# A change to a kernel

A Trainium2 kernel in raw Bass. Each change is traced through the code before it is run; then its result is given, and at the end why.

## The inputs

From the reference program:

~~~python
D_MODEL = 1024
BATCH = 1
SEQ = 256
DEPTH = 2
N_MIXERS = 2
MLA_HEADS = 8
MLA_Q_RANK = 384
MLA_KV_RANK = 256
MLA_NOPE_DIM = 128
MLA_ROPE_DIM = 64
MLA_V_DIM = 128
ROPE_THETA = 10000.0
MOBA_HEADS = 8
MOBA_HEAD_DIM = D_MODEL // MOBA_HEADS
MOBA_BLOCK = 256
MOBA_TOP_K = 3
REL_BUCKETS = 32
REL_MAX_DISTANCE = 1024
D_FF = 4 * D_MODEL
Q_BLOCK = 128
RMS_EPS = 1e-6
N_MLA_LAYERS = (DEPTH + 1) // 2
N_MOBA_LAYERS = DEPTH // 2
DEPTH_2 = 1
GRID_W = 64
CTX_LEN = 256
EPS = 1e-6
NA_HEADS = 8
HEAD_DIM = 64
NA_WIDTH = NA_HEADS * HEAD_DIM
NA_ROWS = 8
NA_COLS = 16
SSD_HEADS = 8
SSD_HEAD_DIM = 64
SSD_WIDTH = SSD_HEADS * SSD_HEAD_DIM
SSD_GROUPS = 2
SSD_STATE = 128
SSD_CONV = 3
SSD_CHUNK = 128
GN = SSD_GROUPS * SSD_STATE
XBC_WIDTH = SSD_WIDTH + 2 * GN
MIX_WIDTH = NA_WIDTH + SSD_WIDTH
IN_WIDTH = 3 * NA_WIDTH + SSD_WIDTH + XBC_WIDTH + 2 * SSD_HEADS
D_FF_2 = 2816
FFN_CONV = 3
_drawn_inputs = setup_inputs
def setup_inputs(seed=0):
    out = dict(first_inputs(seed))
    for name, value in second_inputs(seed + 1).items():
        if name != "x":
            out[name + "_2"] = value
    return out
def setup_inputs(seed=0):
    import zlib
    import numpy as np
    out = dict(_drawn_inputs(seed))
    spreads = {}
    factors = {'mla_q_a_norm': 5.154,
     'mla_kv_a_norm': 3.461,
     'mla_q_nope_norm': 5.835,
     'mla_q_rope_norm': 8.0,
     'mla_k_nope_norm': 7.248,
     'mla_k_rope_norm': 8.0,
     'moba_q_norm': 8.0,
     'moba_k_norm': 8.0,
     'ctx_2': 5.284,
     'ada_b_2': 4.563,
     'norm1_w_2': 3.671,
     'rpb_2': 8.0,
     'ssd_conv_b_2': 57.518,
     'a_log_2': 3.469,
     'ssd_d_2': 64.0,
     'ssd_norm_w_2': 5.502,
     'norm2_w_2': 3.37,
     'ffn_conv_b_2': 35.345}
    for name, (base, spread) in spreads.items():
        noise = np.random.default_rng([zlib.crc32(name.encode()), seed]).standard_normal(out[name].shape)
        drawn = base * np.exp(spread * noise) if base else spread * noise
        out[name] = __import__('jax').numpy.asarray(drawn.astype(out[name].dtype))
    for name, factor in factors.items():
        out[name] = (out[name] * factor).astype(out[name].dtype)
    return out
~~~

## The kernel

This version passes the check below. Parts that the changes do not touch are left out, as marked.

~~~python
import math
from contextlib import ExitStack
import numpy as np
import concourse.bass as bass
from concourse import mybir
F32 = mybir.dt.float32
F32R = mybir.dt.float32r
I32 = mybir.dt.int32
ALU = mybir.AluOpType
ACT = mybir.ActivationFunctionType
AX = mybir.AxisListType
P = 128
T = 256
D = 1024
KD = D // P
EPS = 1e-6
H = 8
QR, KVR, NOPE, ROPE, VD = 384, 256, 128, 64, 128
FF = 4096
BUCKETS = 32
NA = 512
NST = 128
FF2 = 2816
KF2 = FF2 // P
NEG = -1e30
SLOT = 2048
MAGIC = 12582912.0
COLS = dict(attn_norm=16, mlp_norm=16, c_norm=5, q_nope=1, k_nope=1, moba_q=1, moba_k=1, norm1=8, norm2=8,
            ada_cols=32, conv_w=24, conv_b=8, fconv_w=3 * KF2, fconv_b=KF2, ssd_norm=4, c=8, c_ctx=8)
ROWS = dict(q_rope=ROPE, k_rope=ROPE, table=BUCKETS * H, dt_bias=16, a_log=16, ssd_d=8)
CONSTS = dict(ident=128, upto=256, since=256, after=128, before=128, ones=128, causal=384, grid=128, inv_freq=32,
              thresholds=32)
def starts(sizes):
    at, out = 0, {}
    for name, n in sizes.items():
        out[name] = at
        at += n
    out[None] = at
    return out
CA, RA, KA = starts(COLS), starts(ROWS), starts(CONSTS)
GEMMS = [("mla_in", 4, 4, 2), ("mla_uq", 4, 8, 1), ("mla_ukv", 2, 8, 1), ("mla_o", 4, 4, 2), ("mlp0", 32, 16, 1),
# ... lines 42 to 44 left out
def alternate(steps):
    seq = [(0, 0), (0, 1), (1, 0)]
    for s in range(1, steps):
        seq += [(0, s + 1)] if s + 1 < steps else []
        seq.append((1, s))
    return seq
SMALL = [("h0", 4), ("cT", 3), ("kpe", 1), ("qn", 4), ("kn", 4), ("qp", 2), ("att0", 24), ("m0", 4), ("d0", 4),
# ... lines 52 to 86 left out
MLPS = {"mlp0": "d0", "mlp1": "d1", "glu": "d2"}
GC, GU, RELEASED, SU = plan()
ROOTS = [(0, 2), (2, 8), (8, 56), (0, 2), (0, 2), (8, 40), (0, 2), (0, 2), (0, 2), (0, 2), (0, 2), (0, 2)]
HI0 = dict(h0=0, cT=4, m0=7, h1=11, m1=15, hc=19, hx=23, yT=27, m2=29)
LO = dict(h0=4, m0=8, h1=28, m1=32, hc=52, hx=56, m2=60)
LO0 = dict(mlp0=8, mlp1=32, glu=60)
HID0 = dict(mlp0=0, mlp1=16, glu=32)
def causal_order():
    seq = [("S", 0), ("S", 1)]
    for h in range(H):
        seq.append(("P", h))
        if h + 2 < H:
            seq.append(("S", h + 2))
        seq.append(("O", h))
    return seq, {x: n for n, x in enumerate(seq)}
# ... lines 102 to 116 left out
def spread(ap, at, n):
    dims = [list(x) for x in ap.ap]
    dims.insert(1 + at, [0, n])
    return bass.AP(ap.tensor, ap.offset, dims)
def program(nc, weights, x_in, ctx_in, cols_in, rows_in, consts_in, select_in, pos_col_in, pos_row_in, rpb_in, gates_dram,
            final_dram, out):
    with ExitStack() as stack:
        def sbuf(name, shape, dt=F32):
            return stack.enter_context(nc.sbuf_tensor(name, shape, dt))
        def sem(name):
            return stack.enter_context(nc.semaphore(name))
# ... lines 128 to 134 left out
        arena = sbuf("arena", [P, 14336])
# ... lines 136 to 138 left out
        stat = sbuf("stat", [P, 384])
        half = sbuf("half", [P, 48])
        posc = sbuf("posc", [P, 2], I32)
        posr = sbuf("posr", [P, T], I32)
# ... lines 143 to 146 left out
        ps = [stack.enter_context(nc.psum_tensor(f"bank{i}", [P, 512], F32)) for i in range(8)]
        def col(name, a=0, n=None):
            n = COLS[name] - a if n is None else n
            return cols[:, CA[name] + a:CA[name] + a + n]
        def row(name, a=0, n=None):
            n = ROWS[name] - a if n is None else n
            return rows[:, RA[name] + a:RA[name] + a + n]
        def const(name, a=0, n=None):
            n = CONSTS[name] - a if n is None else n
            return consts[:, KA[name] + a:KA[name] + a + n]
        def view(buf, at, *shape):
            n = int(np.prod(shape))
            flat = buf[:, at:at + n]
            if len(shape) == 1:
                return flat
            names = "abcd"[:len(shape)]
            return flat.rearrange(f"p ({' '.join(names)}) -> p {' '.join(names)}", **dict(zip(names, shape)))
# ... lines 164 to 188 left out
        BT = view(arena, 8192, 2, 2 * T)
        CT = view(arena, 9216, 2, T)
        xsr = view(arena, 9728, 2, NA)
        cxsr = view(arena, 10752, 2, NA)
        Bcr = view(arena, 11776, 2, 2, P)
        cbm = view(arena, 12288, 2, 768)
        cum = arena[0:16, 13824:14336]
        tmp = lambda k: arena[:, 12288 + 64 * k:12352 + 64 * k]
        E = view(arena, 6144, 2, 768)
        Wm = view(arena, 2048, 2, 768)
        select = arena[0:16, 0:2048]
        xsT = view(work, 4096, 4, 2 * T)
        xw = view(work, 2048, 2, 2, NA)
        yrow = view(work, 4096, 2, NA)
        h0T = view(work, 5120, 2, NA)
        gact = view(arena, 1024, 2, T)
        prod_t = view(arena, 2048, 2, T)
        final = arena[:, 8192:8192 + D]
        def above(b):
            return bias[:, 3456:3840] if b % 2 else arena[:, 12032:12416]
        def t5_term(b, h):
            at = 8192 + 384 * (5 * (b % 2) + h - 3)
            return arena[:, at:at + 384]
        def act_pair(which, k, a, n):
            return tuple(acts[:, which, p, k * T + a:k * T + a + n] for p in range(2))
        x_in_sb = sem("x_loaded")
        ctx_in_sb = sem("ctx_loaded")
        params_in = sem("params_loaded")
        select_in_sb = sem("select_loaded")
        rpb_loaded = sem("rpb_loaded")
        w_loaded = [sem(f"w_loaded{i}") for i in range(2)]
        hi_ready, lo_ready = sem("w_hi_ready"), sem("w_lo_ready")
        gemm_ready, down_used = sem("gemm_ready"), sem("chunk_used")
        out_hi, hidden_hi, glu_taps = sem("head_out_hi_ready"), sem("hidden_hi_ready"), sem("glu_outer_taps")
        act_hi, act_lo = sem("activation_hi_ready"), sem("activation_lo_ready")
        final_in, gates_in = sem("final_loaded"), sem("gates_loaded")
        t5_start, t5_above, t5_terms = sem("t5_started"), sem("t5_above"), sem("t5_terms")
        gemm_free = [sem(f"gemm_free{i}") for i in range(4)]
        small_ready = sem("small_ready")
        small_free = [sem(f"small_free{i}") for i in range(4)]
        dve_step, act_step, pool_step = sem("dve_step"), sem("act_step"), sem("pool_step")
        normed = sem("rows_normed")
        latents_normed, heads_normed = sem("latents_normed"), sem("heads_normed")
        sq_ready, sq_used = sem("squares_ready"), sem("squares_used")
        angles, rotations = sem("angles_ready"), sem("rotations_ready")
        max_ready, exp_done, probs_ready = sem("max_ready"), sem("exp_done"), sem("probs_ready")
        silu_c = sem("silu_c")
        ada_in = [sem(f"ada_in{i}") for i in range(2)]
        ada_used = sem("ada_used")
        means_ready, roots_ready, half_set = sem("means_ready"), sem("roots_ready"), sem("half_set")
        conv_mid, conv_act = sem("conv_centre"), sem("conv_activated")
        sp_abs, sp_exp, sp_u, sp_ln = (sem("softplus_" + n) for n in ("abs", "exp", "one_plus", "ln"))
        a_exp, dA_ready, ecum_ready = sem("a_exp"), sem("dA_ready"), sem("exp_cum")
        later_exp, xw_ready, seg_exp = sem("later_exp"), sem("xw_ready"), sem("seg_exp")
        w_mat, y_used, nqk_ready = sem("mask_matrix_ready"), sem("mask_matrix_used"), sem("nqk_rotated")
        glu_mid, glu_act = sem("glu_centre"), sem("glu_activated")
        out_ready, stored = sem("out_ready"), sem("stored")
        def gbank(u):
            return ps[u % 4]
        def sbank(u):
            return ps[4 + u % 4]
        def gemm_out(eng, u, i=None):
            eng.wait_ge(gemm_ready, u + 1 if i is None else 4 * i + (u + 1))
        def gemm_gone(eng, u):
            eng.wait_ge(gemm_free[u % 4], u // 4 + 1)
        def small_out(eng, u):
            eng.wait_ge(small_ready, u + 1)
        def small_gone(eng, u):
            eng.wait_ge(small_free[u % 4], u // 4 + 1)
        class Steps:
            def __init__(self, eng, semaphore):
                self.eng, self.sem, self.n, self.turn = eng, semaphore, 0, 0
            def step(self, ins):
                ins.then_inc(self.sem, 1)
                self.n += 1
            def settle(self):
                self.eng.wait_ge(self.sem, self.n + self.turn)
            def enter(self, i, per, first=0):
                self.turn, self.per, self.before = per * i - per * first if first else per * i, per, self.n
            def leave(self, turns):
                assert self.n == self.before + self.per
                self.turn, self.n = 0, self.before + self.per * turns
        seq_c, unit_c = causal_order()
        seq_w, unit_w = window_order()
        def released(eng, c, i=None, per=0):
            kind, value = RELEASED[c]
            semaphore = {"gemm": gemm_ready, "down": down_used, "small": small_ready}[kind]
            eng.wait_ge(semaphore, value if i is None else per * i + value)
        def chunk_width(c):
            for name, n, _, _ in GEMMS:
                j = c - GC[name]
                if 0 <= j < n:
                    key = name if name != "glu" else "glu_down" if alternate(22)[j][0] else "glu_up"
                    return weights[key].shape[2]
        CHUNKS = GC["glu"] + 44
        def quarters_of(n):
            return att[:, 2048 + 512 * n:2560 + 512 * n].rearrange("p (a b) -> p a b", a=4)
        def tokens_of(which, part_, k, t):
            return acts[:, which, part_, :].rearrange("p (k n) -> p k n", n=T)[:, k:k + 4, t * P:(t + 1) * P]
        block = stack.enter_context(nc.Block())
        @block.sync
        def _(sp):
            sp.dma_start(x[:, :, :], x_in).then_inc(x_in_sb, 16)
            def load(name, j, i=None, pitch=0):
                c = GC[name] + j
                is_down, at = alternate(22)[j] if name == "glu" else (0, j)
                w = weights[{0: "glu_up", 1: "glu_down"}[is_down] if name == "glu" else name]
                if c >= 2:
                    sp.wait_ge(lo_ready, c - 1 if i is None else pitch * i + (c - 1))
                src = w[at] if i is None else w[pitch * i + at]
                sp.dma_start(raw[:, c % 2, 0:w.shape[2]], src).then_inc(w_loaded[c % 2], 16)
            def load_all(name):
                for j in range(weights[name].shape[0]):
                    load(name, j)
            def load_loop(name, a, pitch, turns):
                with sp.Fori(0, turns) as i:
                    for j in range(pitch):
                        load(name, a + j, i, pitch)
            def load_mlp(name, turns):
                for j in range(3):
                    load(name, j)
                load_loop(name, 3, 8, turns)
                for j in range(3 + 8 * turns, weights[name].shape[0]):
                    load(name, j)
            for name in ("mla_in", "mla_uq", "mla_ukv", "mla_o"):
                load_all(name)
            load_mlp("mlp0", 3)
            load_loop("qkv", 0, 4, 3)
            load_all("moba_o")
            sp.wait_ge(gemm_ready, GU["mlp1"])
            sp.dma_start(ctx, ctx_in).then_inc(ctx_in_sb, 16)
            load_mlp("mlp1", 3)
            sp.wait_ge(ada_used, 24)
            sp.dma_start(bias[:, :], rpb_in).then_inc(rpb_loaded, 16)
            for name in ("dt", "xs", "bc", "q", "k", "z", "v"):
                load_all(name)
            load("out", 0)
            load("out", 1)
            small_out(sp, SU["nk"] + 1)
            sp.dma_start(select, select_in).then_inc(select_in_sb, 16)
            load("out", 2)
            load("out", 3)
            for j in range(2):
                load("glu", j)
            sp.wait_ge(gemm_ready, GU["out"])
            sp.dma_start(final, final_dram).then_inc(final_in, 16)
            load("glu", 2)
            with sp.Fori(0, 5) as i:
                for j in range(8):
                    c = GC["glu"] + 3 + j
                    w = weights["glu_up" if (j % 2 == 0) else "glu_down"]
                    sp.wait_ge(lo_ready, 8 * i + (c - 1))
                    sp.dma_start(raw[:, c % 2, 0:w.shape[2]], w[4 * i + (2 + j // 2 if j % 2 == 0 else 1 + j // 2)])\
                        .then_inc(w_loaded[c % 2], 16)
            load("glu", 43)
            for t in range(2):
                sp.wait_ge(out_ready, t + 1)
                sp.dma_start(out[:, t, :], xn[:, t, :]).then_inc(stored, 16)
            sp.wait_ge(stored, 32)
        @block.gpsimd
        def _(pool):
            pool.memset(half[:, :], -0.5).then_inc(half_set, 1)
            pool.wait_ge(half_set, 1)
            def roots(first, last):
                for n in range(first, last):
                    a, b = ROOTS[n]
                    pool.wait_ge(means_ready, n + 1)
                    pool.tensor_tensor(stat[:, a:b], stat[:, a:b], half[:, 0:b - a], ALU.pow).then_inc(roots_ready, 1)
            roots(0, 4)
            pool.wait_ge(t5_start, 1)
            def add_terms(b, i=None):
                pool.wait_ge(t5_terms, b if i is None else 2 * i + b)
                for h in range(3, H):
                    acc = bias[:, 384 * h:384 * (h + 1)]
                    pool.tensor_tensor(acc, acc, t5_term(b, h), ALU.add).then_inc(pool_step, 1)
            with pool.Fori(0, (BUCKETS - 2) // 2) as i:
                add_terms(1, i)
                pool.wait_ge(pool_step, 10 * i + 5)
                add_terms(2, i)
                pool.wait_ge(pool_step, 10 * i + 10)
            add_terms(BUCKETS - 1)
            pool.wait_ge(pool_step, 5 * (BUCKETS - 1))
            roots(4, 6)
            pool.wait_ge(small_ready, SU["att1"] + 24)
            for j in range(2):
                pool.dma_start(bias[:, 2048 * j:2048 * j + 2048], weights["ada"][j]).then_inc(ada_in[j], 16)
            roots(6, 8)
            with pool.Fori(1, 12) as i:
                for u in range(2):
                    pool.wait_ge(ada_used, 2 * i + (u - 1))
                    pool.dma_start(bias[:, 2048 * u:2048 * u + 2048], weights["ada"][2 * i + u])\
                        .then_inc(ada_in[u], 16)
            roots(8, len(ROOTS))
        @block.tensor
        def _(pe):
            def small_start(u):
                if u >= 4:
                    pe.wait_ge(small_free[u % 4], u // 4)
            def gemm_start(u, i=None):
                if u >= 4:
                    pe.wait_ge(gemm_free[u % 4], u // 4 if i is None else i + u // 4)
            def weights_in(c, i=None, pitch=0):
                pe.wait_ge(lo_ready, c + 1 if i is None else pitch * i + (c + 1))
            def slot(c, kts, width):
                return tuple(split[:, c % 2, p, 0:kts * width].rearrange("p (k n) -> p k n", k=kts) for p in range(2))
            def product(out_, a, b, first, last):
                pe.matmul(out_, a[0], b[0], start=first, stop=False)
                pe.matmul(out_, a[0], b[1], start=False, stop=False)
                return pe.matmul(out_, a[1], b[0], start=False, stop=last)
            def flip(u, pieces):
                small_start(u)
                for at, src in pieces:
                    k, m = src.shape[0], src.shape[1]
                    ins = pe.transpose(sbank(u)[0:m, at:at + k], src, ident[0:k, 0:k])
                ins.then_inc(small_ready, 1)
            def rows_to_cols(name, count):
                for t in range(2):
                    pe.wait_ge(normed, count + t + 1)
                    for half in range(2):
                        flip(SU[name] + 2 * t + half,
                             [(P * f, xn[:, t, (4 * half + f) * P:(4 * half + f + 1) * P]) for f in range(4)])
            def rows_units(c, u, kts, width, piece, lhs, group=1, i=None, pitch=0):
                pieces = range(0, width, piece)
                for g in range(group):
                    weights_in(c + g, i, pitch)
                    w = slot(c + g, kts, width)
                    for m, a in enumerate(pieces):
                        for t in range(len(lhs)):
                            n = u + len(lhs) * m + t
                            if g == 0:
                                gemm_start(n, i)
# ... lines 420 to 427 left out
            def rows_gemm(name, chunks, kts, width, piece, lhs, group=1):
                per = len(lhs) * (width // piece)
                for j in range(0, chunks, group):
                    rows_units(GC[name] + j, GU[name] + per * (j // group), kts, width, piece, lhs, group)
            def rows_of(which, kts=0):
                return [lambda k, t=t: act_pair(which, kts + k, t * P, P) for t in range(2)]
            def cols_unit(c, u, feats, which, i=None, pitch=0, start_=True):
                w = slot(c, KD, 256)
                gemm_start(u, i)
                for n, (f, wh) in enumerate(zip(feats, which)):
                    for k in range(KD):
                        ins = product(gbank(u)[:, n * T:(n + 1) * T], tuple(p[:, k, f * P:(f + 1) * P] for p in w),
                                      act_pair(wh, k, 0, T), k == 0, k == KD - 1)
                ins.then_inc(gemm_ready, 1)
# ... lines 442 to 444 left out
                def up(n, s, i=None):
                    weights_in(c0 + n, i, 8)
                    cols_unit(c0 + n, u0 + s, (0, 1), (0, 0), i)
# ... lines 448 to 473 left out
            def causal_attention(name, scores, value, count):
                for kind, h in seq_c:
                    u = SU[name] + unit_c[(kind, h)]
                    if kind == "S":
                        small_start(u)
                        scores(u, h)
                    elif kind == "P":
                        pe.wait_ge(probs_ready, count + h + 1)
                        pr = att[:, 1024 + 512 * (h % 2):1024 + 512 * (h % 2) + 384]
                        flip(u, [(0, pr[:, 256:384]), (P, pr[:, 0:128]), (2 * P, pr[:, 128:256])])
                    else:
                        small_gone(pe, SU[name] + unit_c[("P", h)])
                        small_start(u)
                        pt = att[:, 2048 + 1024 * (h % 2):2048 + 1024 * (h % 2) + 384]
                        pe.matmul(sbank(u)[:, 0:T], value(0, h), pt[:, 0:T], start=True, stop=False)
                        pe.matmul(sbank(u)[:, P:T], value(1, h), pt[:, T:384], start=False, stop=True)\
                            .then_inc(small_ready, 1)
# ... lines 491 to 516 left out
            def scores0(u, h):
                a = 64 * (h % 2)
                b = sbank(u)
                pe.matmul(b[:, 0:T], qnT[:, h, P:T], knT[:, h, :], start=True, stop=False)
                pe.matmul(b[:, 0:T], qpT[a:a + 64, h // 2, P:T], kpT[a:a + 64, :], start=False, stop=True)
                pe.matmul(b[:, T:384], qnT[:, h, 0:P], knT[:, h, 0:P], start=True, stop=False)
                pe.matmul(b[:, T:384], qpT[a:a + 64, h // 2, 0:P], kpT[a:a + 64, 0:P], start=False, stop=True)\
                    .then_inc(small_ready, 1)
# ... lines 525 to 542 left out
            def scores1(u, h):
                b = sbank(u)
                pe.matmul(b[:, 0:T], q1T[:, h, P:T], k1T[:, h, :], start=True, stop=True)
                pe.matmul(b[:, T:384], q1T[:, h, 0:P], k1T[:, h, 0:P], start=True, stop=True)\
                    .then_inc(small_ready, 1)
# ... lines 548 to 571 left out
            for t in range(2):
                for half in range(2):
                    flip(SU["hc"] + 2 * t + half,
                         [(P * f, ctx[:, t, (4 * half + f) * P:(4 * half + f + 1) * P]) for f in range(4)])
            rows_to_cols("hx", 10)
            pe.wait_ge(act_lo, LO["hx"])
# ... lines 578 to 693 left out
            def segment(h):
                u = SU["seg"] + h
                small_start(u)
                for d in range(2):
                    ins = pe.matmul(sbank(u)[:, d * T:(d + 1) * T], select[:, (8 * d + h) * P:(8 * d + h + 1) * P],
                                    cum[:, d * T:(d + 1) * T], start=True, stop=True)
                ins.then_inc(small_ready, 1)
# ... lines 701 to 741 left out
        def _(act):
# ... lines 743 to 746 left out
            def copy(out_, in_, scale=None):
                if scale is None:
                    return act.activation(out_, in_, ACT.Copy)
                return act.activation(out_, in_, ACT.Copy, scale=scale)
            def split_hi(c, i=None, pitch=0):
                loads = 16 * (c // 2 + 1)
                act.wait_ge(w_loaded[c % 2], loads if i is None else 8 * pitch * i + loads)
                n = chunk_width(c)
                copy(split[:, c % 2, 0, 0:n], raw[:, c % 2, 0:n]).then_inc(hi_ready, 1)
            def used(c, i=None, pitch=0):
                per = {"gemm": 4, "down": pitch // 2}.get(RELEASED[c][0], 0)
                released(act, c, i, per)
                if c + 2 < CHUNKS:
                    split_hi(c + 2, i, pitch)
            def empty(u, dst, n=512, scale=None, a=0):
                gemm_out(act, u)
                src = gbank(u)[:, a:a + n]
                copy(dst, src, scale).then_inc(gemm_free[u % 4], 1)
            def small_empty(u, dst, n=512, scale=None):
                small_out(act, u)
                copy(dst, sbank(u)[:, 0:n], scale).then_inc(small_free[u % 4], 1)
            def pair(buf, n):
                return buf[:, 2 * n:2 * n + 2, 0:T]
            def halves(u, n=2, m=T):
                return sbank(u)[:, 0:n * m].rearrange("p (a b) -> p a b", a=n)
            def pair_empty(u, dst, scale=None):
                small_out(act, u)
                copy(dst, halves(u), scale).then_inc(small_free[u % 4], 1)
            def cols_hi(name, which=0):
                for n in range(4):
                    small_gone(act, SU[name] + n)
                    copy(tokens_of(which, 0, 4 * (n % 2), n // 2), quarters_of(n)).then_inc(act_hi, 1)
            def mlp(name, steps, turns, hidden, beside=None):
                c0, seq = GC[name], alternate(steps)
                def chunk(n, i=None):
                    used(c0 + n, i, 8)
                    if not seq[n][0]:
                        hidden(seq[n][1], i)
                    if beside:
                        beside(n, i)
# ... lines 787 to 815 left out
                for m in range(8):
                    u, t, p = GU[name] + m, m % 2, m // 2
                    if m % per == 0:
                        used(GC[name] + m // per)
                    gemm_out(act, u)
                    if n >= 2:
                        act.wait_ge(sq_used, n - 1)
                    w = 192 if each == 192 else NOPE
                    src = gbank(u)[:, 0:2 * each].rearrange("p (a b) -> p a b", a=2)[:, :, 0:w]
                    sq = att[:, 512 * (n % 2):512 * (n % 2) + 2 * w].rearrange("p (a b) -> p a b", a=2)
                    act.activation(sq, src, ACT.Square).then_inc(sq_ready, 1)
                    copy(dst[:, t, 2 * each * p:2 * each * (p + 1)], gbank(u)[:, 0:2 * each])\
                        .then_inc(gemm_free[u % 4], 1)
                    n += 1
            small_empty(SU["kpe"], kpT, T)
            for n in range(4):
                pair_empty(SU["qn"] + n, pair(qnT, n), col("q_nope"))
            for n in range(4):
                pair_empty(SU["kn"] + n, pair(knT, n), col("k_nope"))
            for n in range(2):
                pair_empty(SU["qp"] + n, pair(qpT, n))
            def causal_attention(name, count):
                def probabilities(h):
                    b = h % 2
                    act.wait_ge(max_ready, count + h + 1)
                    for tile, a, n in ((1, 0, 256), (0, 256, 128)):
                        ins = act.activation(att[:, 1024 + 512 * b + a:1024 + 512 * b + a + n],
                                             att[:, 512 * b + a:512 * b + a + n], ACT.Exp,
                                             bias=stat[:, 56 + 2 * b + tile:57 + 2 * b + tile],
                                             accum_out=stat[:, 60 + 2 * b + tile:61 + 2 * b + tile])
                    ins.then_inc(exp_done, 1)
                def transposed(h):
                    u = SU[name] + unit_c[("P", h)]
                    small_empty(u, att[:, 2048 + 1024 * (h % 2):2048 + 1024 * (h % 2) + 384], 384)
                def head_out(h):
                    u = SU[name] + unit_c[("O", h)]
                    small_out(act, u)
                    copy(acts[:, 1, 0, h * T:(h + 1) * T], sbank(u)[:, 0:T]).then_inc(out_hi, 1)
                for h in range(H + 2):
                    if h < H:
                        probabilities(h)
                    if 1 <= h <= H:
                        transposed(h - 1)
                    if h >= 2:
                        head_out(h - 2)
            causal_attention("att0", 0)
            def all_used(name, n):
                for j in range(n):
                    used(GC[name] + j)
            def t5_terms_of(b, i=None):
                if b == 0:
                    return
                k = 0 if i is None else i
                act.wait_ge(t5_above, 8 * k + b)
                if b > 2:
                    act.wait_ge(pool_step, 40 * k + 5 * (b - 2))
                for h in range(3, H):
                    ins = copy(t5_term(b, h), above(b), deltas[:, bass.ds(8 * H * k + (H * b + h), 1)])
                ins.then_inc(t5_terms, 1)
            def square_relu(name, beside=None):
                def hidden(s, i=None):
                    u = GU[name] + s
                    act.activation(relu_t[:, s % 2, :], gbank(u)[:, :], ACT.Relu).then_inc(gemm_free[u % 4], 1)
                    act.wait_ge(gemm_free[u % 4], u // 4 + 1 if i is None else i + (u // 4 + 1))
                    act.activation(acts[:, 1, 0, 512 * (s % 2):512 * (s % 2) + 512], relu_t[:, s % 2, :], ACT.Square)\
                        .then_inc(hidden_hi, 1)
                mlp(name, 16, 3, hidden, beside)
            all_used("mla_o", 4)
            cols_hi("m0")
            square_relu("mlp0", t5_terms_of)
            cols_hi("h1")
            c0, u0 = GC["qkv"], GU["qkv"]
            with act.Fori(0, 2) as i:
                for j in range(4):
                    used(c0 + j, i, 4)
                    for m in range(j - 1, j + 1) if j % 2 else ():
                        u = u0 + m
                        gemm_out(act, u, i)
                        act.wait_ge(sq_used, 4 * i + (15 + m))
                        act.activation(att[:, 512 * (m % 2):512 * (m % 2) + 512], gbank(u)[:, :], ACT.Square)\
                            .then_inc(sq_ready, 1)
                        copy(qkv[:, m % 2, bass.ds(i * 1024 + 512 * (m // 2), 512)], gbank(u)[:, :])\
                            .then_inc(gemm_free[u % 4], 1)
            for j in range(4):
                used(c0 + 8 + j)
                for m in range(j - 1, j + 1) if j % 2 else ():
                    empty(u0 + 8 + m, qkv[:, m % 2, 2048 + 512 * (m // 2):2560 + 512 * (m // 2)])
            for n in range(4):
                pair_empty(SU["q1"] + n, pair(q1T, n), col("moba_q"))
            for n in range(4):
                pair_empty(SU["k1"] + n, pair(k1T, n), col("moba_k"))
            causal_attention("att1", H)
            all_used("moba_o", 4)
            cols_hi("m1")
            square_relu("mlp1")
            cols_hi("hc", 1)
            cols_hi("hx")
            used(GC["dt"])
            act.wait_ge(sp_abs, 1)
            act.activation(tmp(2), tmp(1), ACT.Exp, scale=-1.0).then_inc(sp_exp, 1)
            act.activation(stat[:, 80:96], row("a_log"), ACT.Exp).then_inc(a_exp, 1)
            act.wait_ge(sp_u, 1)
            act.activation(tmp(4), tmp(3), ACT.Ln).then_inc(sp_ln, 1)
            conv_units = [(GU["xs"] + f, xsT[:, f, :], 512) for f in range(4)] \
                + [(GU["bc"] + g, BT[:, g, :], 512) for g in range(2)] \
                + [(GU["bc"] + 2 + g, CT[:, g, :], 256) for g in range(2)]
            for j in range(4):
                used(GC["xs"] + j)
                for n in (2 * j, 2 * j + 1):
                    u, y, m = conv_units[n]
                    gemm_out(act, u)
                    act.activation(y, gbank(u)[:, 0:m], ACT.Identity, scale=col("conv_w", 3 * n + 1, 1),
                                   bias=col("conv_b", n, 1)).then_inc(conv_mid, 1)
                for n in (2 * j, 2 * j + 1):
                    u, y, m = conv_units[n]
                    gemm_gone(act, u)
                    act.activation(y, y, ACT.Silu).then_inc(conv_act, 1)
            all_used("q", 2)
            for j in range(2):
                used(GC["k"] + j)
# ... lines 936 to 961 left out
            def pair_out(p):
                gemm_out(act, GU["na_o"] + p)
                copy(acts[:, 1, 0, p * T:(p + 1) * T], gbank(GU["na_o"] + p)[:, 0:T]).then_inc(out_hi, 1)
# ... lines 965 to 993 left out
            def glu(s, i=None):
                u, b, k = GU["glu"] + s, s % 2, 0 if i is None else i
                w = cols[:, bass.ds(12 * k + (CA["fconv_w"] + 3 * s + 1), 1)]
                bb = cols[:, bass.ds(4 * k + (CA["fconv_b"] + s), 1)]
                act.activation(gact[:, b, :], gbank(u)[:, 0:T], ACT.Identity, scale=w, bias=bb).then_inc(glu_mid, 1)
                act.wait_ge(glu_taps, 4 * k + (s + 1))
                act.activation(gact[:, b, :], gact[:, b, :], ACT.Silu).then_inc(glu_act, 1)
                act.wait_ge(gemm_free[u % 4], u // 4 + 1 + k)
                copy(acts[:, 1, 0, 512 * b:512 * b + T], prod_t[:, b, :]).then_inc(hidden_hi, 1)
            mlp("glu", 22, 4, glu)
        @block.vector
        def _(v):
# ... lines 1006 to 1008 left out
            def inverse_rms(at, widths):
                a = at
                for n, width in widths:
                    ins = v.tensor_scalar(stat[:, a:a + n], stat[:, a:a + n], 1.0 / width, EPS, ALU.mult, ALU.add)
                    a += n
                    if (n, width) != widths[-1] or a - at != sum(w[0] for w in widths):
                        step(ins)
                ins.then_inc(means_ready, 1)
                roots.append((at, a))
                assert roots[-1] == ROOTS[len(roots) - 1]
                v.wait_ge(roots_ready, len(roots))
            def sum_squares(src, junk, at):
                step(v.tensor_tensor_reduce(out=junk, in0=src, in1=src, scale=1.0, scalar=0.0, op0=ALU.mult,
                                            op1=ALU.add, accum_out=stat[:, at:at + 1]))
            def norm_rows(src, dst, junk):
                for t in range(2):
                    sum_squares(src[:, t, :], junk[:, t, :], t)
                settle()
                inverse_rms(0, [(2, D)])
                for t in range(2):
                    v.tensor_scalar(dst[:, t, :], src[:, t, :], stat[:, t:t + 1], None, ALU.mult).then_inc(normed, 1)
            def quarters(u):
                return sbank(u)[:, :].rearrange("p (a b) -> p a b", a=4)
            def split_lo(c, i=None, pitch=0):
                v.wait_ge(hi_ready, c + 1 if i is None else pitch * i + (c + 1))
                n = chunk_width(c)
                v.tensor_tensor(split[:, c % 2, 1, 0:n], raw[:, c % 2, 0:n], split[:, c % 2, 0, 0:n].bitcast(F32),
                                ALU.subtract).then_inc(lo_ready, 1)
            def used(c, i=None, pitch=0):
                if c + 2 < CHUNKS:
                    split_lo(c + 2, i, pitch)
            def all_used(name, n):
                for j in range(n):
                    used(GC[name] + j)
# ... lines 1043 to 1063 left out
            def scaled_lo(name, n, k0, tiles, gain, hi):
                u = SU[name] + n
                v.wait_ge(act_hi, hi)
                for a in range(tiles):
                    at = (k0 + a) * T
                    ins = v.scalar_tensor_tensor(acts[:, 1, 1, at:at + T], sbank(u)[:, a * T:(a + 1) * T],
                                                 gain[:, a:a + 1], acts[:, 1, 0, at:at + T].bitcast(F32),
                                                 ALU.mult, ALU.subtract)
                    if a < tiles - 1:
                        step(ins)
                ins.then_inc(small_free[u % 4], 1)
            def add_units(units, ns, small=False, gate=None):
                free, bank = (small_free, sbank) if small else (gemm_free, gbank)
                for n in ns:
                    u, half, t = units + n, n // 2, n % 2
                    dst = x[:, t, 512 * half:512 * (half + 1)]
                    (small_out if small else gemm_out)(v, u)
                    if gate is None:
                        v.tensor_tensor(dst, bank(u)[:, :], dst, ALU.add).then_inc(free[u % 4], 1)
                    else:
                        tm = att[:, 512 * n:512 * (n + 1)]
                        v.tensor_tensor(tm, bank(u)[:, :], gates[:, gate, 512 * half:512 * (half + 1)], ALU.mult)\
                            .then_inc(free[u % 4], 1)
                for n in ns:
                    (small_gone if small else gemm_gone)(v, units + n)
                if gate is not None:
                    for n in ns:
                        half, t = n // 2, n % 2
                        dst = x[:, t, 512 * half:512 * (half + 1)]
                        step(v.tensor_tensor(dst, dst, att[:, 512 * n:512 * (n + 1)], ALU.add))
                    settle()
            def project_to_x(name, gate=None):
                for j in range(4):
                    used(GC[name] + j)
                    if j % 2:
                        add_units(GU[name], (j - 1, j), gate=gate)
            def mlp(name, steps, turns, per, hidden, beside=None, peel=0):
                c0, seq = GC[name], alternate(steps)
                def chunk(n, i=None):
                    used(c0 + n, i, 8)
                    if not seq[n][0]:
                        hidden(seq[n][1], i)
                    if beside:
                        beside(n, i)
# ... lines 1108 to 1221 left out
            def causal_attention(name, scale, bias_of, count):
                def logits(h):
                    b = h % 2
                    u = SU[name] + unit_c[("S", h)]
                    small_out(v, u)
                    lg = att[:, 512 * b:512 * b + 384]
                    v.scalar_tensor_tensor(lg, sbank(u)[:, 0:384], scale, bias_of(h), ALU.mult, ALU.add)\
                        .then_inc(small_free[u % 4], 1)
                    small_gone(v, u)
                    step(v.tensor_reduce(stat[:, 57 + 2 * b:58 + 2 * b], lg[:, 0:256], AX.X, ALU.max, negate=True))
                    v.tensor_reduce(stat[:, 56 + 2 * b:57 + 2 * b], lg[:, 256:384], AX.X, ALU.max, negate=True)\
                        .then_inc(max_ready, 1)
                def normalise(h):
                    b = h % 2
                    v.wait_ge(exp_done, count + h + 1)
                    step(v.reciprocal(stat[:, 64 + 2 * b:66 + 2 * b], stat[:, 60 + 2 * b:62 + 2 * b]))
                    settle()
                    pr = att[:, 1024 + 512 * b:1024 + 512 * b + 384]
                    step(v.tensor_scalar(pr[:, 0:256], pr[:, 0:256], stat[:, 65 + 2 * b:66 + 2 * b], None, ALU.mult))
                    v.tensor_scalar(pr[:, 256:384], pr[:, 256:384], stat[:, 64 + 2 * b:65 + 2 * b], None, ALU.mult)\
                        .then_inc(probs_ready, 1)
                def head_lo(h):
                    u = SU[name] + unit_c[("O", h)]
                    v.wait_ge(out_hi, count + h + 1)
                    v.tensor_tensor(acts[:, 1, 1, h * T:(h + 1) * T], sbank(u)[:, 0:T],
                                    acts[:, 1, 0, h * T:(h + 1) * T].bitcast(F32), ALU.subtract)\
                        .then_inc(small_free[u % 4], 1)
                for h in range(H + 2):
                    if h < H:
                        logits(h)
                    if 1 <= h <= H:
                        normalise(h - 1)
                    if h >= 2:
                        head_lo(h - 2)
# ... lines 1256 to 1259 left out
            def square_relu(name):
                def hidden(s, i=None):
                    u, b = GU[name] + s, s % 2
                    v.wait_ge(gemm_free[u % 4], u // 4 + 1 if i is None else i + (u // 4 + 1))
                    step(v.tensor_tensor(square_t[:, b, :], relu_t[:, b, :], relu_t[:, b, :], ALU.mult))
                    settle()
                    v.wait_ge(hidden_hi, HID0[name] + s + 1 if i is None else 4 * i + (HID0[name] + s + 1))
                    v.tensor_tensor(acts[:, 1, 1, 512 * b:512 * b + 512], square_t[:, b, :],
                                    acts[:, 1, 0, 512 * b:512 * b + 512].bitcast(F32), ALU.subtract)\
                        .then_inc(act_lo, 1)
                return hidden
            table = row("table")
            step(v.tensor_scalar(dist[:, 0:256], posr[:, :], -1.0, posf[:, 1:2], ALU.mult, ALU.add))
            step(v.tensor_scalar(dist[:, 256:384], posr[:, 0:P], -1.0, posf[:, 0:1], ALU.mult, ALU.add))
            step(v.tensor_tensor(deltas[:, H:], table[:, H:], table[:, 0:-H], ALU.subtract))
            for h in range(H):
                ins = v.tensor_scalar(bias[:, 384 * h:384 * h + 384], const("causal"), table[:, h:h + 1], None, ALU.add)
                if h < H - 1:
                    step(ins)
            ins.then_inc(t5_start, 1)
            v.wait_ge(t5_start, 1)
            def bucket_step(b, i=None):
                if b == 0:
                    return
                k = 0 if i is None else i
                settle()
                if b > 2:
                    v.wait_ge(t5_terms, 8 * k + (b - 2))
                v.tensor_scalar(above(b), dist, const("thresholds")[:, bass.ds(8 * k + b, 1)], None, ALU.is_ge)\
                    .then_inc(t5_above, 1)
                v.wait_ge(t5_above, 8 * k + b)
                for h in range(3):
                    acc = bias[:, 384 * h:384 * h + 384]
                    step(v.scalar_tensor_tensor(acc, above(b), deltas[:, bass.ds(8 * H * k + (H * b + h), 1)], acc,
                                                ALU.mult, ALU.add))
            mlp("mlp0", 16, 3, 28, square_relu("mlp0"), bucket_step)
            add_units(SU["d0"], range(4), small=True)
            norm_rows(x, xn, xn)
            cols_out("h1", col("attn_norm", 8, 8))
            with v.Fori(0, 2) as i:
                for j in range(4):
                    used(GC["qkv"] + j, i, 4)
                    for m in range(j - 1, j + 1) if j % 2 else ():
                        v.wait_ge(sq_ready, 4 * i + (17 + m))
                        sq = att[:, 512 * (m % 2):512 * (m % 2) + 512].rearrange("p (a b) -> p a b", a=4)
                        v.tensor_reduce(stat[:, bass.ds(8 * i + (8 + 16 * (m % 2) + 4 * (m // 2)), 4)], sq, AX.X,
                                        ALU.add).then_inc(sq_used, 1)
            for j in range(8, 12):
                used(GC["qkv"] + j)
            v.wait_ge(sq_used, 24)
            inverse_rms(8, [(32, P)])
            for u in range(12):
                gemm_gone(v, GU["qkv"] + u)
            for t in range(2):
                qk = qkv[:, t, 0:2 * D].rearrange("p (h d) -> p h d", d=P)
                ins = v.tensor_tensor(qk, qk, spread(stat[:, 8 + 16 * t:24 + 16 * t], 1, P), ALU.mult)
                if t:
                    ins.then_inc(heads_normed, 1)
                else:
                    step(ins)
            v.wait_ge(pool_step, 5 * (BUCKETS - 1))
            causal_attention("att1", 1.0 / math.sqrt(P), lambda h: bias[:, 384 * h:384 * h + 384], H)
            project_to_x("moba_o")
            norm_rows(x, xn, xn)
            cols_out("m1", col("mlp_norm", 8, 8))
            v.wait_ge(ctx_in_sb, 16)
            norm_rows(ctx, ctx, xn)
            v.wait_ge(silu_c, 1)
            def ada_half(n, i=None):
                if not 3 <= n < 3 + 24:
                    return
                k = 0 if i is None else i
                chunk, half_ = (n - 3) // 2, (n - 3) % 2
                v.wait_ge(ada_in[half_], 64 * k + 16 * (chunk + 1))
                if half_:
                    v.wait_ge(ada_used, 8 * k + (2 * chunk + 1))
                outs = [(0, chunk * 512)] + ([(1, (12 + chunk) * 512)] if i is None else [])
                for kk in range(4):
                    w = bias[:, 2048 * half_ + 512 * kk:2048 * half_ + 512 * (kk + 1)]
                    if kk:
                        settle()
                    for who, at in outs:
                        dst = arena[:, bass.ds(2048 * k + (4096 + at), 512)]
                        if half_ == 0 and kk == 0:
                            ins = v.tensor_scalar(dst, w, sc[:, who, 0:1], None, ALU.mult)
                        else:
                            ins = v.scalar_tensor_tensor(dst, w, sc[:, who, 4 * half_ + kk:4 * half_ + kk + 1], dst,
                                                         ALU.mult, ALU.add)
                        if kk == 3 and (who, at) == outs[-1]:
                            ins.then_inc(ada_used, 1)
                        else:
                            step(ins)
            mlp("mlp1", 16, 3, 28, square_relu("mlp1"), ada_half, peel=1)
            add_units(SU["d1"], range(4), small=True)
            norm_rows(x, xn, xn)
            u = SU["ada"]
            small_out(v, u)
            step(v.tensor_tensor(adac[:, 0:32], sbank(u)[:, 0:32], col("ada_cols"), ALU.add))
            v.tensor_tensor(adac[:, 32:48], sbank(u)[:, 32:48], col("ada_cols", 0, 16), ALU.add)\
                .then_inc(small_free[u % 4], 1)
            settle()
            small_gone(v, u)
            for dst, scale, gain in ((48, 8, "norm1"), (56, 24, "norm2"), (64, 40, "norm1")):
                step(v.scalar_tensor_tensor(adac[:, dst:dst + 8], adac[:, scale:scale + 8], 1.0, col(gain),
                                            ALU.add, ALU.mult))
            v.wait_ge(gates_in, 16)
            for g in range(4):
                u = SU["ada"] + 1 + g
                small_out(v, u)
                v.tensor_tensor(gates[:, g // 2, 512 * (g % 2):512 * (g % 2) + 512], sbank(u)[:, :],
# ... lines 1370 to 1478 left out
            def window_logits(i):
                h, t, b = i // 2, i % 2, i % 2
                u = SU["na"] + unit_w[("S", i)]
                small_out(v, u)
                bs = bias[:, (8 * t + h) * T:(8 * t + h + 1) * T]
                step(v.tensor_tensor(sbank(u)[:, 0:T], sbank(u)[:, 0:T], bs, ALU.add))
                settle()
                v.tensor_reduce(stat[:, 56 + b:57 + b], sbank(u)[:, :], AX.X, ALU.max, negate=True)\
                    .then_inc(max_ready, 1)
            def window_normalise(i):
                b = i % 2
                small_gone(v, SU["na"] + unit_w[("S", i)])
                step(v.reciprocal(stat[:, 64 + b:65 + b], stat[:, 60 + b:61 + b]))
                settle()
                pr = att[:, 1024 + 512 * b:1536 + 512 * b]
                v.tensor_scalar(pr, pr, stat[:, 64 + b:65 + b], None, ALU.mult).then_inc(probs_ready, 1)
            def pair_lo(p):
                u = GU["na_o"] + p
                v.wait_ge(out_hi, 2 * H + p + 1)
                v.tensor_tensor(acts[:, 1, 1, p * T:(p + 1) * T], gbank(u)[:, 0:T],
                                acts[:, 1, 0, p * T:(p + 1) * T].bitcast(F32), ALU.subtract)\
                    .then_inc(gemm_free[u % 4], 1)
# ... lines 1501 to 1509 left out
            def decay(h):
                u = SU["seg"] + h
                small_out(v, u)
                for n, (a, e, src, t) in enumerate(parts):
                    c = 256 + 16 * t + h if n < 2 else 256 + 32 + 16 * t + 8 + h
                    ins = v.tensor_scalar(E[:, h % 2, a:e], sbank(u)[:, src:src + e - a], stat[:, c:c + 1], 0.0,
                                          ALU.subtract, ALU.min)
                    if n == 3:
                        ins.then_inc(small_free[u % 4], 1)
                    else:
                        step(ins)
            def matrix(h):
                v.wait_ge(seg_exp, h + 1)
                if h >= 2:
                    v.wait_ge(y_used, h - 1)
                for n, (a, e, src, t) in enumerate(parts):
                    c = 96 + 16 * t + h if n < 2 else 96 + 16 * t + 8 + h
                    ins = v.scalar_tensor_tensor(Wm[:, h % 2, a:e], E[:, h % 2, a:e], stat[:, c:c + 1],
                                                 cbm[:, h // 4, a:e], ALU.mult, ALU.mult)
                    if n == 3:
                        ins.then_inc(w_mat, 1)
                    else:
                        step(ins)
# ... lines 1533 to 1610 left out
def t5_thresholds():
    n = np.arange(1, 4096)
    exact = BUCKETS // 2
    large = exact + (np.log(n.astype(np.float32) / np.float32(exact)) / np.float32(math.log(1024 / exact))
                     * np.float32(BUCKETS - exact)).astype(np.int32)
    bucket = np.where(n < exact, n, np.minimum(large, BUCKETS - 1))
    return np.array([0] + [n[bucket >= b][0] for b in range(1, BUCKETS)], np.float32)
def constants():
    i = np.arange(P)
# ... lines 1620 to 1622 left out
    def put(name, a):
        c[:, KA[name]:KA[name] + CONSTS[name]] = a
# ... lines 1625 to 1642 left out
def kernel(**inputs):
# ... lines 1644 to 1646 left out
    def chunks(w, kts, width):
        k, n = w.shape
        w = w.reshape(k // (P * kts), kts, P, n // width, width)
        return np.ascontiguousarray(w.transpose(3, 0, 2, 1, 4).reshape(-1, P, kts * width))
# ... lines 1651 to 1654 left out
    def mlp(layer):
        parts = (chunks(g["mlp_w_in"][layer], KD, 256), chunks(g["mlp_w_out"][layer], 2, D))
        return np.stack([parts[down][step] for down, step in alternate(FF // 256)])
# ... lines 1658 to 1668 left out
    def tiles(a):
        return a.reshape(-1, P).T
# ... lines 1671 to 1712 left out
    def dram(name, a):
        arrays[name] = a
        return nc.dram_tensor(name, a.shape, mybir.dt.from_np(a.dtype), kind="ExternalInput").ap()
# ... lines 1716 to 1719 left out
    out = nc.dram_tensor("out", (P, 2, D), F32, kind="ExternalOutput").ap()
# ... lines 1721 to 1725 left out
~~~

## The check

Each version is built for the chip and then run in the instruction-level simulator with its race detector on. The run must end, and the outputs must be finite and agree with the reference within bounds. A version can fail by a data race, a semaphore race, a deadlock, NaN or inf, wrong values, a read of memory that it has not written, or a refusal by the build. The simulator fills memory that was never written with NaN and refuses most reads of bytes that still belong to an earlier tile.

## Change 1, to the kernel above

~~~diff
--- before.py
+++ after.py
@@ -235,7 +235,7 @@
         silu_c = sem("silu_c")
         ada_in = [sem(f"ada_in{i}") for i in range(2)]
         ada_used = sem("ada_used")
-        means_ready, roots_ready, half_set = sem("means_ready"), sem("roots_ready"), sem("half_set")
+        means_ready, roots_ready = sem("means_ready"), sem("roots_ready")
         conv_mid, conv_act = sem("conv_centre"), sem("conv_activated")
         sp_abs, sp_exp, sp_u, sp_ln = (sem("softplus_" + n) for n in ("abs", "exp", "one_plus", "ln"))
         a_exp, dA_ready, ecum_ready = sem("a_exp"), sem("dA_ready"), sem("exp_cum")
@@ -347,8 +347,8 @@
             sp.wait_ge(stored, 32)
         @block.gpsimd
         def _(pool):
-            pool.memset(half[:, :], -0.5).then_inc(half_set, 1)
-            pool.wait_ge(half_set, 1)
+            pool.memset(half[:, :], -0.5).then_inc(pool_step, 1)
+            pool.wait_ge(pool_step, 1)
             def roots(first, last):
                 for n in range(first, last):
                     a, b = ROOTS[n]
@@ -363,11 +363,11 @@
                     pool.tensor_tensor(acc, acc, t5_term(b, h), ALU.add).then_inc(pool_step, 1)
             with pool.Fori(0, (BUCKETS - 2) // 2) as i:
                 add_terms(1, i)
-                pool.wait_ge(pool_step, 10 * i + 5)
+                pool.wait_ge(pool_step, 10 * i + 6)
                 add_terms(2, i)
-                pool.wait_ge(pool_step, 10 * i + 10)
+                pool.wait_ge(pool_step, 10 * i + 11)
             add_terms(BUCKETS - 1)
-            pool.wait_ge(pool_step, 5 * (BUCKETS - 1))
+            pool.wait_ge(pool_step, 5 * (BUCKETS - 1) + 1)
             roots(4, 6)
             pool.wait_ge(small_ready, SU["att1"] + 24)
             for j in range(2):
@@ -862,13 +862,14 @@
             def all_used(name, n):
                 for j in range(n):
                     used(GC[name] + j)
-            def t5_terms_of(b, i=None):
-                if b == 0:
+            def t5_terms_of(n, i=None):
+                b = n - 1
+                if b < 1:
                     return
                 k = 0 if i is None else i
                 act.wait_ge(t5_above, 8 * k + b)
-                if b > 2:
-                    act.wait_ge(pool_step, 40 * k + 5 * (b - 2))
+                if b >= 2:
+                    act.wait_ge(pool_step, 40 * k + (5 * (b - 2) + 1))
                 for h in range(3, H):
                     ins = copy(t5_term(b, h), above(b), deltas[:, bass.ds(8 * H * k + (H * b + h), 1)])
                 ins.then_inc(t5_terms, 1)
@@ -883,6 +884,7 @@
             all_used("mla_o", 4)
             cols_hi("m0")
             square_relu("mlp0", t5_terms_of)
+            t5_terms_of(BUCKETS)
             cols_hi("h1")
             c0, u0 = GC["qkv"], GU["qkv"]
             with act.Fori(0, 2) as i:
@@ -1317,7 +1319,7 @@
                     ins.then_inc(heads_normed, 1)
                 else:
                     step(ins)
-            v.wait_ge(pool_step, 5 * (BUCKETS - 1))
+            v.wait_ge(pool_step, 5 * (BUCKETS - 1) + 1)
             causal_attention("att1", 1.0 / math.sqrt(P), lambda h: bias[:, 384 * h:384 * h + 384], H)
             project_to_x("moba_o")
             norm_rows(x, xn, xn)
~~~

### Trace

1. The hunks in order.
   - Semaphores: `half_set` is no longer allocated.
   - Pool, start: the memset of `half` now increments `pool_step`, and the pool waits for 1.
   - Pool, T5 loop: the waits become `10 * i + 6`, `10 * i + 11` and `5 * (BUCKETS - 1) + 1`.
   - ACT, `t5_terms_of(n, i)`: it now handles `b = n - 1`, returns for `b < 1`, and waits on `pool_step` from b = 2 with target `40 * k + (5 * (b - 2) + 1)`. It touches `t5_term` (arena), `above` (arena or bias) and `deltas`.
   - ACT, after `mlp0`: one added call, `t5_terms_of(BUCKETS)`.
   - Vector, before `att1`: the wait becomes `5 * (BUCKETS - 1) + 1`.

2. Pool counts. The memset gives `pool_step` = 1, and `roots` increments `roots_ready`, not `pool_step`. In `Fori(0, 15)`, trip 0 reaches 1 + 5 = 6 after `add_terms(1)` and 11 after `add_terms(2)`. Trip 7 starts at 71 and reaches 76 and 81, against waits of 10·7+6 = 76 and 81. Trip 14 ends at 151, against 10·14+11 = 151. `add_terms(31)` brings 156, and 5·31+1 = 156 is the wait on both the pool and the vector engine. Each wait is met only by all increments so far.

3. Is `half` still ordered before its first read? The pool reads it in `roots(0, 4)`, after `pool.wait_ge(pool_step, 1)`. At that point the memset is the only `pool_step` increment issued, so no other can meet the wait. The printed gpsimd block has the only printed uses of `half` and of `half_set`. This closes on the wait. The Trainium skill's GPSIMD reference asks for a wait on the producer's completion semaphore when another core's partitions are read, and this wait would cover even that.

4. Which b values does ACT produce? `alternate(16)` has 3 + 14·2 + 1 = 32 entries, n = 0..31. `load_mlp` and the `used(c0 + n, i, 8)` pitch show n = 0..2 peeled, n = 3..10 looped three times, then 27..31. ACT's `mlp` is partly left out, but the printed `chunk` calls `beside(n, i)` in that scheme.
   - n = 0 gives b = -1 and n = 1 gives b = 0, both returns. n = 2 gives b = 1.
   - Loop, k = 0: n = 3..10 gives b = 2..9. k = 1 gives true b = 10..17, k = 2 gives 18..25.
   - Tail: n = 27..31 gives b = 26..30. The added call gives b = 31.
   
   All of 1..31 occur once, in order, so `t5_terms` still counts to 31. Without the added call the pool would wait for ever at `t5_terms` >= 31; the call is present.

5. Parities and indices. The loop adds 8k to b, which is even, so `b % 2` in `above(b)` and `t5_term(b, h)` is the true parity. Column `8 * H * k + (H * b + h)` is at most 128 + 72 + 7 = 207 in the loop and 248 + 7 = 255 for b = 31, inside the 256 table columns. `deltas` from column `H` on is written by the vector engine before `t5_start`, and ACT's `t5_above` wait comes after that write.

6. Does the changed guard matter? The old loop began at b = 3, so `b > 2` held there always. The new one traces b = 2 once for all three turns. With `b > 2` the wait would be absent at k = 1, where true b = 10 overwrites the even buffer last used by b = 8. The new guard `b >= 2` waits for 40k + 1. At k = 1 that is 41 = 1 + 5·8, exactly the additions through bucket 8. At k = 2 it is 81 = 1 + 5·16, through bucket 16. At k = 0 it is 1, the memset, harmless. Middle case: b = 5, k = 1 is true 13, target 40+15+1 = 56 = 1+5·11. Tail: b = 26 needs 121 = 1+5·24; b = 31 needs 146 = 1+5·29. Every reuse of a term buffer waits for the pool's reads two buckets back.

7. Can the pool's earlier increments reach a target in the wrong state? All `pool_step` increments are on the pool, and the pool's additions for bucket b need `t5_terms` >= b. Before ACT writes b the count is at most 1 + 5(b-1), and the target 1 + 5(b-2) needs every addition up to b-2. The pool's own waits after each group of five keep groups from mixing. No semaphore race is seen.

8. `above` reuse. Vector bucket b, from b = 3, waits `t5_terms` >= 8k + (b - 2) before writing `above(b)`, and ACT has then finished reading `above(b-2)`. ACT's read of bucket b is later in its program, but it still waits `t5_above` >= 8k + b. The vector engine cannot write `above(b+2)` until `t5_terms` reaches b. The extra lag is therefore held by the existing handshake.

9. Does the lag close a cycle? Vector at chunk n waits for terms n-2, which ACT now issues beside chunk n-1.
   - Vector's `split_lo` at chunk n waits for ACT's `split_hi` of chunk n+2, issued in ACT's chunk n, after its beside of n-1. So the `t5_terms` wait adds no later ACT point.
   - ACT's beside at n-1 needs `t5_above` n-2, from vector chunk n-2, and pool additions through n-4, which need terms n-4.
   - First case: vector b = 3 waits for terms 1, issued at ACT's n = 2, which needs `t5_above` 1 from vector chunk 1.
   - Last case: vector b = 31 waits for terms 29, issued at ACT's n = 30.
   
   All edges point backwards, so no cycle forms.

10. The added call at the end. ACT waits for `t5_above` 31 from vector chunk 31 and `pool_step` 146. The vector engine then does `add_units` on d0 and `norm_rows`, and waits for root 4. The pool reaches `roots(4, 6)` only after 156, which needs ACT's b = 31. ACT issues that before `cols_hi("h1")`, so it does not wait on the norm. No deadlock.

11. Could later writes hit b = 31's operands? It reads `bias[:, 3456:3840]` and writes arena 10112..12032. Between vector chunk 31 and root 4, the vector engine writes x, xn and stat. Where `deltas`, `qkv` and the other views lie is left out. The old term 31 was likewise not awaited by the vector engine before root 4, so the unordered window gains no new vector writes. Everything from `h1` on follows root 4, hence the pool's last reads and ACT's last term. The DMAs into `bias` are issued by the pool after that. The late term crosses no new writer.

12. The final bias. `causal_attention("att1", ...)` reads all heads. Heads 3..7 come from the pool, completed at 156, and heads 0..2 from vector steps. With the old 155 this wait alone would not cover the fifth addition of bucket 31, head 7; 156 covers it.

13. Weighing. The printed gpsimd block holds every `pool_step` increment, and every printed wait on it was shifted by one. The riskiest new access is ACT's write of `t5_term` for b = 2 in loop turns 1 and 2, which `if b >= 2` with target `40 * k + (5 * (b - 2) + 1)` closes. The next is the late bucket 31, closed by `t5_terms_of(BUCKETS)` and the pool's order before root 4. The values computed are the same. The forecast is a pass; what remains is the left-out lines.

Verdict before the run: it passes the check (chance of passing: 93 in 100).

### Result

The version passed the check.

## Why change 1 passed

A near version failed with a data race:

~~~text
RaceCondition: Single-core race (core 0)
WRITE(arena) without proper synchronization with prior op READ(arena) which is Pool instruction #46, but this WRITE is only synchronized with Pool instructions through #45.
Prior Instruction I-520 :  PL TensorTensor wait:S[t5_terms]>=R[Pool_tmp_517] out=[dt.float32@bias_set+1152:[[4096, 128], [1, 384]]] in=[dt.float32@bias_set+1152:[[4096, 128], [1, 384]], dt.float32@arena_set+8192:[[14336, 128], [1, 384]]] op=AluOpType.add  update:S[pool_step]++1
[cut]
~~~

From that version to this one:

~~~diff
--- before.py
+++ after.py
@@ -236,5 +236,5 @@
         ada_in = [sem(f"ada_in{i}") for i in range(2)]
         ada_used = sem("ada_used")
-        means_ready, roots_ready, half_set = sem("means_ready"), sem("roots_ready"), sem("half_set")
+        means_ready, roots_ready = sem("means_ready"), sem("roots_ready")
         conv_mid, conv_act = sem("conv_centre"), sem("conv_activated")
         sp_abs, sp_exp, sp_u, sp_ln = (sem("softplus_" + n) for n in ("abs", "exp", "one_plus", "ln"))
@@ -348,6 +348,6 @@
         @block.gpsimd
         def _(pool):
-            pool.memset(half[:, :], -0.5).then_inc(half_set, 1)
-            pool.wait_ge(half_set, 1)
+            pool.memset(half[:, :], -0.5).then_inc(pool_step, 1)
+            pool.wait_ge(pool_step, 1)
             def roots(first, last):
                 for n in range(first, last):
@@ -364,9 +364,9 @@
             with pool.Fori(0, (BUCKETS - 2) // 2) as i:
                 add_terms(1, i)
-                pool.wait_ge(pool_step, 10 * i + 5)
+                pool.wait_ge(pool_step, 10 * i + 6)
                 add_terms(2, i)
-                pool.wait_ge(pool_step, 10 * i + 10)
+                pool.wait_ge(pool_step, 10 * i + 11)
             add_terms(BUCKETS - 1)
-            pool.wait_ge(pool_step, 5 * (BUCKETS - 1))
+            pool.wait_ge(pool_step, 5 * (BUCKETS - 1) + 1)
             roots(4, 6)
             pool.wait_ge(small_ready, SU["att1"] + 24)
@@ -869,6 +869,6 @@
                 k = 0 if i is None else i
                 act.wait_ge(t5_above, 8 * k + b)
-                if b > 2:
-                    act.wait_ge(pool_step, 40 * k + 5 * (b - 2))
+                if b >= 2:
+                    act.wait_ge(pool_step, 40 * k + (5 * (b - 2) + 1))
                 for h in range(3, H):
                     ins = copy(t5_term(b, h), above(b), deltas[:, bass.ds(8 * H * k + (H * b + h), 1)])
@@ -1320,5 +1320,5 @@
                 else:
                     step(ins)
-            v.wait_ge(pool_step, 5 * (BUCKETS - 1))
+            v.wait_ge(pool_step, 5 * (BUCKETS - 1) + 1)
             causal_attention("att1", 1.0 / math.sqrt(P), lambda h: bias[:, 384 * h:384 * h + 384], H)
             project_to_x("moba_o")
~~~

The riskiest place is ACT's reuse of the two term buffers when the loop turns. With `b = n - 1`, the body traces b = 2..9, so its first trace stands for buckets 2, 10 and 18. `if b >= 2` with `40 * k + (5 * (b - 2) + 1)` makes that trace wait for 1, 41 and 81: the memset, then the additions through buckets 8 and 16.

The near version had `if b > 2`, so it traced no `pool_step` wait at b = 2 in any turn. Its last wait before bucket 10 was bucket 9's, 5·7 = 35 additions. The message fits: Pool #46 reads `arena_set+8192`, the even buffer for h = 3, and the write is synchronised only through #45. If #45 is addition 35, #46 is addition 36, the first of bucket 8. The message does not print the write; likely it is ACT's `copy` for bucket 10.

The original kernel also had `b > 2`, but its loop began at b = 3, so every looped trace waited. The deciding rule comes from the code and the message: a buffer that another engine reads may be rewritten only after a wait covering its last reader. At bucket 10 the wait on `t5_above` covers the vector engine's mask, but not the pool's reads of bucket 8. Counting the memset shifts every target by one and keeps the k = 0 target at 1.

The trace in hindsight. The forecast was right. Step 6 decided it, finding the guard and the bucket 8 to 10 reuse that the message fits; its targets 41, 56, 81, 121 and 146 recount correctly. One side statement in step 11 is false: "The DMAs into `bias` are issued by the pool". The sync engine also issues one, `sp.dma_start(bias[:, :], rpb_in)`, behind `sp.wait_ge(ada_used, 24)`, so it too comes after bucket 31. Steps 4 and 9 rest on the partly left-out `mlp`, and step 11 on left-out view placements. The pass settles those doubts for the simulator only; no chip run is shown.

To carry over. When a software-pipelined step is shifted against a rolled loop, list which iteration the first traced body position now stands for in later turns, and check that a guard meant for the first buffers does not drop the reuse wait there.
